# A change to a kernel

A Trainium2 kernel in Tile. Each change is traced through the code before it is run; then its result is given, and at the end why.

## The inputs

From the reference program:

~~~python
D_MODEL = 1024
BATCH = 1
SEQ = 1024
DEPTH = 1
GRID_W = 64
NA_HEAD_DIM = 64
NA_WIDTH = D_MODEL // 2
NA_HEADS = NA_WIDTH // NA_HEAD_DIM
NA_KH = 8
NA_KW = 16
GLA_HEADS = 4
GLA_VAL_WIDTH = D_MODEL - NA_WIDTH
GLA_DV = GLA_VAL_WIDTH // GLA_HEADS
GLA_DK = GLA_DV // 2
GLA_KEY_WIDTH = GLA_HEADS * GLA_DK
GLA_GATE_RANK = 16
GLA_GATE_NORM = 16.0
GLA_CHUNK = 64
D_MIX = NA_WIDTH + GLA_VAL_WIDTH
D_FF = 4 * D_MODEL
IN_SPLITS = [NA_WIDTH, NA_WIDTH, NA_WIDTH,
             GLA_KEY_WIDTH, GLA_KEY_WIDTH, GLA_VAL_WIDTH, GLA_VAL_WIDTH,
             GLA_GATE_RANK, GLA_GATE_RANK]
D_IN = sum(IN_SPLITS)
EPS = 1e-6
kernel_name = "hybrid_natten_gla_encoder_block"
_drawn_inputs = setup_inputs
def setup_inputs(seed: int = 0) -> dict:
    key = jax.random.key(seed)
    ks = jax.random.split(key, 16)
    nrm = lambda k, shape, s: jax.random.normal(k, shape, jnp.float32) * s
    L = DEPTH
    return {
        "x": nrm(ks[0], (BATCH, SEQ, D_MODEL), 1.0),
        "ln_mix_g": 1.0 + nrm(ks[1], (L, D_MODEL), 0.02),
        "w_in": nrm(ks[2], (L, D_MODEL, D_IN), D_MODEL ** -0.5),
        "na_rpb": nrm(ks[3], (L, NA_HEADS, 2 * NA_KH - 1, 2 * NA_KW - 1), 0.02),
        "gla_gate_up_fwd": nrm(ks[4], (L, GLA_GATE_RANK, GLA_KEY_WIDTH), GLA_GATE_RANK ** -0.5),
        "gla_gate_bias_fwd": nrm(ks[5], (L, GLA_KEY_WIDTH), 0.1),
        "gla_gate_up_bwd": nrm(ks[6], (L, GLA_GATE_RANK, GLA_KEY_WIDTH), GLA_GATE_RANK ** -0.5),
        "gla_gate_bias_bwd": nrm(ks[7], (L, GLA_KEY_WIDTH), 0.1),
        "gla_norm_g": 1.0 + nrm(ks[8], (L, GLA_DV), 0.02),
        "w_out": nrm(ks[9], (L, D_MIX, D_MODEL), D_MIX ** -0.5),
        "ln_ff_g": 1.0 + nrm(ks[10], (L, D_MODEL), 0.02),
        "w_ff1": nrm(ks[11], (L, D_MODEL, D_FF), D_MODEL ** -0.5),
        "w_ff2": nrm(ks[12], (L, D_FF, D_MODEL), D_FF ** -0.5),
        "ln_final_g": 1.0 + nrm(ks[13], (D_MODEL,), 0.02),
    }
def setup_inputs(seed=0):
    import zlib
    import numpy as np
    out = dict(_drawn_inputs(seed))
    spreads = {}
    factors = {'ln_mix_g': 2.951,
     'na_rpb': 41.136,
     'gla_gate_bias_fwd': 4.035,
     'gla_gate_bias_bwd': 4.263,
     'gla_norm_g': 6.445,
     'ln_ff_g': 10.278,
     'ln_final_g': 7.498}
    for name, (base, spread) in spreads.items():
        noise = np.random.default_rng([zlib.crc32(name.encode()), seed]).standard_normal(out[name].shape)
        drawn = base * np.exp(spread * noise) if base else spread * noise
        out[name] = __import__('jax').numpy.asarray(drawn.astype(out[name].dtype))
    for name, factor in factors.items():
        out[name] = (out[name] * factor).astype(out[name].dtype)
    return out
~~~

## The kernel

This version passes the check below. Parts that the changes do not touch are left out, as marked.

~~~python
from contextlib import ExitStack
import numpy as np
import concourse.bass as bass
import concourse.tile as tile
from concourse import mybir
from concourse._compat import with_exitstack
from concourse.masks import make_identity
F32 = mybir.dt.float32
F32R = mybir.dt.float32r
U32 = mybir.dt.uint32
AF = mybir.ActivationFunctionType
ALU = mybir.AluOpType
PSUM = bass.MemoryType.PSUM
DRAM = bass.MemoryType.DRAM
P = 128
D = 1024
T = 1024
H = 512
NK = D // P
ROWS, COLS = 16, 64
NB = 8
CW = 8
NH = 8
GH = 4
CH = 64
NCH = T // CH
FF = 4096
FCH = 4
EPS = 1e-6
LNSH = 2.0 ** -44
NEG = -1.0e36
GLA_PRE = 11
# ... lines 33 to 44 stand in the diff
SOON_V = 50
NA_PRE = 8
NA_LATE = 4
NA_NEXT = 1
NA_FILL = (
    ((4, 1, 2), (1, 2, 1), (2, 3, 2), (1, 2, 2), (1, 0, 3), (2, 2, 2), (2, 4, 4), (1, 2, 1)),
    ((2, 2, 2), (2, 1, 3), (3, 3, 1), (2, 1, 3), (2, 1, 1), (2, 2, 2), (2, 2, 2), (1, 2, 2)),
    ((2, 2, 1), (1, 2, 3), (2, 3, 3), (2, 2, 2), (2, 0, 2), (2, 2, 1), (2, 2, 4), (0, 2, 2)),
    ((1, 1, 1), (1, 2, 1), (0, 5, 7), (0, 2, 5), (2, 1, 2), (2, 0, 1), (2, 1, 3), (2, 1, 12)),
)
WARM = 8
@with_exitstack
def block_kernel(ctx, tc, xT, g_mix, w_in, w_z, rpb, na_mask, gu, gb, g_gla, sel_f, sel_b,
                 rst, w_out, g_ff, w1, w2, g_fin, out):
    nc = tc.nc
    V, S, DMA, G = nc.vector, nc.scalar, nc.sync, nc.gpsimd
    L = "left"
    R = "right"
    pool = lambda name, side, bufs=1: tc.tile_pool(name=name, bufs=bufs, side=side)
    ps = ctx.enter_context(tc.tile_pool(name="ps", bufs=2, space=PSUM))
    dr = ctx.enter_context(tc.tile_pool(name="dr", bufs=1, space=DRAM))
    cst = ctx.enter_context(pool("cst", L))
    ctx.enter_context(pool("padl", L)).tile([P, 16], F32, tag="padl", name="padl")
    stg_stack = ExitStack()
    stg = stg_stack.enter_context(pool("stg", L, 2))
    ctx.enter_context(pool("padr", R)).tile([P, 24], F32, tag="padr", name="padr")
    def bank(tag, name):
        return ps.tile([P, H], F32, tag=tag, name=name)
# ... lines 73 to 82 left out
    for t, a in ((gff, g_ff), (gfin, g_fin), (ggla, g_gla), (gbs, gb)):
        G.dma_start(t, a)
# ... lines 85 to 89 left out
    G.tensor_scalar(gbn, gbs, -1.0, None, op0=ALU.mult)
# ... lines 91 to 99 left out
    class Fill:
        def __init__(self):
            self.gens, self.lates = [], []
        def add(self, gen, name=None):
            self.gens.append((gen, name))
        def later(self, steps, do, name):
            self.lates.append([steps, do, name])
        def step(self):
            try:
                next(self.gens[0][0])
            except StopIteration:
                self.gens.pop(0)
                return 0
            for t in self.lates:
                t[0] -= 1
            while self.lates and self.lates[0][0] <= 0:
                self.lates.pop(0)[1]()
            return 1
        def run(self, steps=1 << 30):
            while steps > 0 and self.gens:
                steps -= self.step()
        def at(self, table, *place):
            for i in place:
                table = table[i]
            self.run(table)
        def until(self, name):
            while any(n == name for _, n in self.gens):
                self.step()
            while any(t[2] == name for t in self.lates):
                self.lates.pop(0)[1]()
    def weights(block, eng=None):
# ... lines 131 to 141 stand in the diff
        wl = stg.tile([P, D], F32R, tag="wl", name="wl")
        for i in range(steps):
            c = slice(i * D // steps, (i + 1) * D // steps)
            S.copy(wh[:, c], wf[:, c])
            (eng or V).tensor_tensor(wl[:, c], wf[:, c], wh[:, c].bitcast(F32), op=ALU.subtract)
        return wh, wl
    def product(dst, w, xh, xl, ks=range(NK), woff=0, first=True, last=True):
        wh, wl = w
        for k in ks:
            a = wh[:, woff + k * P: woff + (k + 1) * P]
            b = wl[:, woff + k * P: woff + (k + 1) * P]
            h, l = xh(k), xl(k)
            PE.matmul(dst, a, h, start=first and k == ks[0], stop=False)
            PE.matmul(dst, a, l, start=False, stop=False)
            PE.matmul(dst, b, h, start=False, stop=last and k == ks[-1])
            yield
    def run(gen):
        for _ in gen:
            pass
    def rstd_from(v, scale, wk, tag, n, tmp=None, bufs=1, y=None, split=False):
        if y is None:
            y = wk.tile([P, n], F32, tag=tag + "y", name=tag + "y")
        t = wk.tile([P, n], F32, tag=tmp or tag + "t", name=tag + "t", bufs=bufs)
        S.activation(t, v, AF.Ln, bias=epsb, scale=scale * LNSH)
        S.activation(y, t, AF.Exp, bias=expb, scale=-0.5)
        u = wk.tile([P, n], F32, tag=tmp or tag + "u", name=tag + "u", bufs=bufs)
        if split:
            V.tensor_scalar(u, v, -0.5 * scale, -0.5 * EPS, op0=ALU.mult, op1=ALU.add)
        else:
            S.activation(u, v, AF.Identity, bias=epsn, scale=-0.5 * scale)
        S.activation(t, y, AF.Square)
        V.tensor_tensor(t, t, u, op=ALU.mult)
        V.scalar_tensor_tensor(y, t, 1.5, y, op0=ALU.add, op1=ALU.mult)
        return y
    yg_pool = ctx.enter_context(ExitStack())
    yg_p = yg_pool.enter_context(pool("yg", L))
    yg = [yg_p.tile([P, T], F32, tag=f"yg{h}", name=f"yg{h}") for h in range(GH)]
    n_stack = ExitStack()
    n_p = n_stack.enter_context(pool("nT", R))
    nh = n_p.tile([P, NK, T], F32R, tag="nh", name="nh")
    nl = n_p.tile([P, NK, T], F32R, tag="nl", name="nl")
    rms = n_p.tile([P, T], F32, tag="rms", name="rms")
    def proj_part(d, w, c0, n):
# ... lines 185 to 196 stand in the diff
    guh = g0.tile([P, GH * P], F32R, tag="guh", name="guh")
    gul = g0.tile([P, GH * P], F32R, tag="gul", name="gul")
    rsts = g0.tile([P, H], F32, tag="rsts", name="rsts")
    qd, kd = {}, {}
# ... lines 201 to 207 stand in the diff
                dst = dic[2 * g + i]
                a, b = (slice(0, 64), slice(64, 128))[::1 - 2 * i]
                V.scalar_tensor_tensor(dst[a, c], d[a, :], sc, rms[a, c], op0=ALU.mult, op1=ALU.mult)
                S.copy(dst[b, c], dst[a, c])
        return ev
    Q = 256
    with pool("x", R) as xp:
        xq, wf0 = [], []
        wzf = xp.tile([P, NK, 32], F32, tag="wzf", name="wzf")
        wz = xp.tile([P, NK, P], F32R, tag="wz", name="wz")
        V.memset(wz.bitcast(U32), 0)
        guf = xp.tile([P, GH * P], F32, tag="guf", name="guf")
        def load_x(q):
            xs = xp.tile([P, NK, Q], F32, tag="xs", name="xs", bufs=4)
            for k0, k1 in ((0, 2), (2, 4), (4, 6), (6, 8)) if q == 0 else ((0, 4), (4, 8)):
                DMA.dma_start(xs[:, k0:k1, :], xT[:, k0:k1, q * Q:(q + 1) * Q])
            xq.append(xs)
        def load_w(blk):
            wf = stg.tile([P, D], F32, tag="wf", name="wf")
            for c in (slice(0, D // 2), slice(D // 2, D)):
                DMA.dma_start(wf[:, c], w_in[blk, :, c])
            wf0.append(wf)
        def do_x(q):
            sl = slice(q * Q, (q + 1) * Q)
            xs = xq[q]
            for k in range(NK):
                S.activation(nh[:, k, sl], xs[:, k, :], AF.Copy, scale=gmix[:, k:k + 1])
                V.scalar_tensor_tensor(nl[:, k, sl], xs[:, k, :], gmix[:, k:k + 1],
                                       nh[:, k, sl].bitcast(F32), op0=ALU.mult, op1=ALU.subtract)
        def do_norm(q):
            sl = slice(q * Q, (q + 1) * Q)
            sq = xq[q]
            for k in range(0, NK, 4):
                if q < 2:
                    G.tensor_tensor(sq[:, k:k + 4, :], sq[:, k:k + 4, :], sq[:, k:k + 4, :], op=ALU.mult)
                else:
                    S.activation(sq[:, k:k + 4, :], sq[:, k:k + 4, :], AF.Square)
            V.tensor_tensor(sq[:, 0:4, :], sq[:, 0:4, :], sq[:, 4:8, :], op=ALU.add)
            V.tensor_tensor(sq[:, 0:2, :], sq[:, 0:2, :], sq[:, 2:4, :], op=ALU.add)
            V.tensor_tensor(sq[:, 0, :], sq[:, 0, :], sq[:, 1, :], op=ALU.add)
            v = bank("t", "ssq")
            PE.matmul(v[:, :Q], ones, sq[:, 0, :], start=True, stop=True)
            rstd_from(v[:, :Q], 1.0 / D, xp, "n", Q, y=rms[:, sl])
# ... lines 251 to 265 left out
        def qk_mm(bb, tag, w, q):
# ... lines 267 to 269 left out
            run(proj_part(bb[hf], w, q * Q, Q))
        warm = bank("mm", "warm")
        for _ in range(WARM):
# ... lines 273 to 285 left out
        w_q0 = split(wf0[0], steps=2)
        qk_mm(qb, "s", w_q0, 0)
        w_k0 = split(wf0[1], steps=2)
# ... lines 289 to 309 left out
        G.dma_start(guf, gu)
        G.dma_start(rsts, rst)
# ... lines 312 to 319 left out
    def na_proj(p, nm, parts, tmp):
        def ev(hf, d):
            t = tmp()
            with tc.high_priority(offset=SOON):
                V.tensor_tensor(t, d, rms[:, hf * H:(hf + 1) * H], op=ALU.mult)
            x = [perm(x, hf) for x in parts]
            for i in range(2):
                own, other = slice(i * 64, i * 64 + 64), slice(64 - i * 64, 128 - i * 64)
                ti, hi = nat(t[own, :]), x[i][own]
                S.copy(hi, ti)
                if nm == "k":
                    S.copy(x[i][other], ti)
                lo, eng = (x[2][own], V) if nm == "k" else (x[i][other], G)
                eng.tensor_tensor(lo, ti, hi.bitcast(F32), op=ALU.subtract)
        return proj({"q": 12, "k": 16}[nm] + p, ev)
    yn_p = yg_pool.enter_context(pool("yn", L))
    q0 = [yn_p.tile([P, T], F32R, tag=f"yn{2 + i}", name=f"q0{i}") for i in range(2)]
    rpb1 = dr.tile([CW, NH, 3, 31, CW], F32, tag="rpb1", name="rpb1")
    rpb2 = dr.tile([P, NH, 3, P], F32, tag="rpb2", name="rpb2")
    def bias_cols(cs):
        for c in cs:
            for dl in range(3):
                o = 8 * dl + 7 - c
                DMA.dma_start(rpb1[c, :, dl, :, :], rpb[:, :, o:o + CW])
    def bias_rows(rs):
        for r in rs:
# ... lines 346 to 352 stand in the diff
            vt = gp.tile([P, NCH // 2, P], F32, tag="vtok", name=f"vtok{h}", bufs=2)
            vtok[h] = vt
            def ev(hf, d):
                tmp = gp.tile([P, H], F32, tag="g1", name="vtmp", bufs=2)
                with tc.high_priority(offset=SOON):
                    V.tensor_tensor(tmp, d, rms[:, hf * H:(hf + 1) * H], op=ALU.mult)
                def transposes():
                    tb = bank("t", f"vt{h}_{hf}")
                    for i in range(4):
                        PE.transpose(tb[:, i * P:(i + 1) * P], tmp[:, i * P:(i + 1) * P], ident)
                    S.copy(vt[:, hf * 4:(hf + 1) * 4, :], tb.rearrange("p (a b) -> p a b", a=4))
                fill.later(GLA_LATE, transposes, ("v", h))
            yield from proj(4 + h, ev)
        def gla_r(h):
            def ev(hf, d):
                c = slice(hf * H, (hf + 1) * H)
                t = gp.tile([P, H], F32, tag="g0", name="rt", bufs=2)
                m = gp.tile([P, H], F32, tag="g1", name="rm", bufs=2)
                with tc.high_priority(offset=SOON):
                    V.tensor_tensor(m, d, rms[:, c], op=ALU.mult)
                S.activation(t, m, AF.Abs)
                S.activation(t, t, AF.Exp, scale=-1.0)
# ... lines 375 to 381 left out
                else:
                    gated.add((h, hf))
            return proj(8 + h, ev)
        def make_masks():
            selF = gp.tile([P, 1, P], F32, tag="selF", name="selF")
            selB = gp.tile([P, 1, P], F32, tag="selB", name="selB")
            G.dma_start(selF, sel_f)
            G.dma_start(selB, sel_b)
            asb = [gp.tile([P, 4, P], F32, tag=f"asb{i}", name=f"asb{i}") for i in range(2)]
            for a in asb:
                G.memset(a, 0.0)
            masks.extend([selF, selB, asb])
        def gla_gates(h, between=0):
            b = g0.tile([P, T], F32, tag="b", name=f"b{h}")
            for hf in range(2):
                c = slice(hf * H, (hf + 1) * H)
                go(hf * between)
                d = bank("s", f"la{h}_{hf}")
                PE.matmul(d, guh[:, h * P:(h + 1) * P], zT[:, c], start=True, stop=False)
                PE.matmul(d, gul[:, h * P:(h + 1) * P], zT[:, c], start=False, stop=True)
                t = gp.tile([P, H], F32, tag="g0", name="lt", bufs=2)
                m = gp.tile([P, H], F32, tag="g1", name="lm", bufs=2)
                S.activation(t, d, AF.Abs, bias=gbs[:, h:h + 1])
                S.activation(m, d, AF.Relu, bias=gbn[:, h:h + 1], scale=-1.0)
                S.activation(t, t, AF.Exp, scale=-1.0)
                S.activation(t, t, AF.Ln, bias=1.0)
                V.tensor_tensor(m, m, t, op=ALU.add)
                V.tensor_tensor_scan(b[0:64, c], rsts[0:64, :], m[0:64, :], 0.0,
                                     op0=ALU.mult, op1=ALU.add)
                V.tensor_tensor_scan(b[64:128, c][:, ::-1], rsts[64:128, ::-1], m[64:128, ::-1],
                                     0.0, op0=ALU.mult, op1=ALU.add)
            return b
        def gla_keys(h, b):
            b3 = b.rearrange("p (n c) -> p n c", c=CH)
            kD = g0.tile([P, T], F32, tag="kD", name=f"kD{h}")
            dec = gp.tile([P, NCH], F32, tag="dec", name=f"dec{h}", bufs=2)
            bl = gp.tile([P, NCH], F32, tag="bl", name=f"bl{h}")
            for (lo, hi, e) in ((0, 64, CH - 1), (64, 128, 0)):
                V.tensor_copy(bl[lo:hi, :], b3[lo:hi, :, e])
            S.activation(dec, bl, AF.Exp, scale=-1.0 / 16)
            V.tensor_tensor(kD.rearrange("p (n c) -> p n c", c=CH), b3,
                            bl.unsqueeze(2).to_broadcast([P, NCH, CH]), op=ALU.subtract)
            S.activation(kD, kD, AF.Exp, scale=1.0 / 16)
            V.tensor_tensor(kD, kD, kd[h], op=ALU.mult)
            qD = gp.tile([P, T], F32, tag="qD", name=f"qD{h}", bufs=2)
            kI = gp.tile([P, T], F32, tag="kI", name=f"kI{h}", bufs=2)
            S.activation(kI, b, AF.Exp, scale=1.0 / 16)
            V.tensor_tensor(kI, kI, kd[h], op=ALU.mult)
            S.activation(qD, b, AF.Exp, scale=-1.0 / 16)
            V.tensor_tensor(qD, qD, qd[h], op=ALU.mult)
            return dec, kD, qD, kI
        def gla_ktok(h, kD):
            kt = g0.tile([P, NCH // 2, P], F32, tag="kt", name=f"kt{h}", bufs=2)
            for hf in range(2):
                tb = bank("t", f"kt{h}_{hf}")
# ... lines 437 to 440 left out
            st = gp.tile([P, NCH, P], F32, tag="st", name=f"st{h}")
            G.memset(st[0:64, 0, :], 0.0)
            G.memset(st[64:128, NCH - 1, :], 0.0)
            return kt, st
        def gla_contrib(h, kt, st, hf):
            cb = [bank("s", f"c{h}_{hf}_{i}") for i in range(2)]
            for i in range(8):
                n = hf * 8 + i
                o = 64 * (n % 2)
                PE.matmul(cb[n % 2][:, (i // 2) * P:(i // 2 + 1) * P],
                          kt[o:o + 64, n // 2, :], vtok[h][o:o + 64, n // 2, :],
# ... lines 452 to 459 left out
        def gla_within(h, hf, qD, kI):
            selF, selB, asb = masks
            a = [bank("s", f"a{h}_{hf}_{i}") for i in range(2)]
# ... lines 463 to 471 left out
        def gla_scan(dec, st):
            for i in range(1, NCH - 1):
                V.scalar_tensor_tensor(st[0:64, i + 1, :], st[0:64, i, :], dec[0:64, i:i + 1],
                                       st[0:64, i + 1, :], op0=ALU.mult, op1=ALU.add)
                j = NCH - 1 - i
                V.scalar_tensor_tensor(st[64:128, j - 1, :], st[64:128, j, :], dec[64:128, j:j + 1],
                                       st[64:128, j - 1, :], op0=ALU.mult, op1=ALU.add)
        def gla_intra(h, hf):
            ob = bank("o", f"o{h}_{hf}")
            for i in range(4):
                PE.matmul(ob[:, i * P:(i + 1) * P], vtok[h][:, hf * 4 + i, :], masks[2][hf][:, i, :],
                          start=i == 0, stop=False, skip_group_check=True)
            return ob
        def gla_inter(hf, ob, st, qD):
            for i in range(8):
                n = hf * 8 + i
                PE.matmul(ob[:, i * CH:(i + 1) * CH], st[:, n, :], qD[:, n * CH:(n + 1) * CH],
                          start=False, stop=i == 7, skip_group_check=True)
            sq = gp.tile([P, H], F32, tag="g0", name="osq", bufs=2)
            S.activation(sq, ob, AF.Square)
            return sq
        def gla_norm(h, hf, ob, sq):
            c = slice(hf * H, (hf + 1) * H)
            v = bank("t", f"ov{h}_{hf}")
            PE.matmul(v, ones, sq, start=True, stop=True)
            r = rstd_from(v, 1.0 / P, gp, "n", H, "g1", 2)
            if (h, hf) in gated:
                V.tensor_tensor(r, yg[h][:, c], r, op=ALU.mult)
            V.tensor_tensor(yg[h][:, c], r, ob, op=ALU.mult)
            normed.add((h, hf))
        def gla_qk(g):
            for which, blk in ((0, g), (1, 2 + g)):
# ... lines 504 to 513 stand in the diff
        for h in range(GH):
            if not masks:
                make_masks()
            fill.until(("q", h // 2))
            dec, kD, qD, kI = gla_keys(h, bs[h])
            fill.at(GLA_FILL, h, 0)
            kt, st = gla_ktok(h, kD)
            bias_cols(range(2 * h, 2 * h + 2))
            fill.at(GLA_FILL, h, 1)
            fill.until(("v", h))
            gla_contrib(h, kt, st, 0)
            fill.at(GLA_FILL, h, 2)
            gla_contrib(h, kt, st, 1)
            gla_scan(dec, st)
            fill.at(GLA_FILL, h, 3)
            gla_within(h, 0, qD, kI)
            fill.at(GLA_FILL, h, 4)
            gla_within(h, 1, qD, kI)
            fill.at(GLA_FILL, h, 5)
            if h + 1 < GH:
                bs[h + 1] = gla_gates(h + 1)
            ob = [gla_intra(h, 0)]
            fill.at(GLA_FILL, h, 6)
            ob.append(gla_intra(h, 1))
            fill.at(GLA_FILL, h, 7)
            sq = [gla_inter(0, ob[0], st, qD)]
            fill.at(GLA_FILL, h, 8)
            sq.append(gla_inter(1, ob[1], st, qD))
            fill.at(GLA_FILL, h, 9)
            gla_norm(h, 0, ob[0], sq[0])
            fill.at(GLA_FILL, h, 10)
            gla_norm(h, 1, ob[1], sq[1])
        bias_rows(range(ROWS))
        fill.run()
    gla_stack.close()
    yn_q = yg_pool.enter_context(pool("yn01", L))
    yn = [yn_q.tile([P, T], F32, tag=f"yn{h}", name=f"yn{h}") for h in range(2)]
    KO = (4, 5, 6, 7, 0, 1, 2, 3)
    yhl, vhl = {}, {}
    yk = lambda k: yn[k] if k < 4 else yg[k - 4]
    half = lambda pl, name: pl.tile([P, NK, 2, H], F32R, tag="half", name=name)
    def to_parts(hf, ks, eng):
        c = slice(hf * H, (hf + 1) * H)
        t = yhl[hf]
        for k in ks:
            i = KO.index(k)
            S.copy(t[:, i, 0, :], yk(k)[:, c])
            (eng if i % 2 else V).tensor_tensor(t[:, i, 1, :], yk(k)[:, c], t[:, i, 0, :].bitcast(F32), op=ALU.subtract)
    def out_mm(o, hf, w, ks):
        t = yhl[hf]
        return product(o, w, lambda k: t[:, KO.index(k), 0, :], lambda k: t[:, KO.index(k), 1, :], ks=ks)
    def sums(hf, d, ks, eng=None, w=None, ahead=()):
        w = w or weights(w_out[d], eng)
        o = bank("mm", f"op{hf}_{d}")
        for i, _ in enumerate(out_mm(o, hf, w, ks)):
            to_parts(hf, ahead[i:i + 1], G)
            yield
        add(hf, d, o)
    def add(hf, d, o):
        c = slice(hf * H, (hf + 1) * H)
        with tc.high_priority(offset=SOON_O):
            V.tensor_tensor(hT[:, d, c], hT[:, d, c], o, op=ALU.add)
    with pool("na", L) as ap, pool("qkv", L) as qp:
        msk = ap.tile([P, 4, P], F32, tag="msk", name="msk")
        G.dma_start(msk, na_mask)
        def bias_for(p):
            bt = ap.tile([P, 2, 7, P], F32, tag="bt", name=f"bt{p}")
            DMA.dma_start(bt[:, :, 0:3, :], rpb2[:, 2 * p:2 * p + 2, :, :])
            rows = msk[:, 3:4, :].to_broadcast([P, 2, P])
            for i in range(2):
                for o, src, m in ((3, 1, rows), (5, 0, rows), (0, 0, msk[:, 0:3, :])):
                    n = 3 if o == 0 else 2
                    V.scalar_tensor_tensor(bt[:, i, o:o + n, :], bt[:, i, src:src + n, :], 8.0, m,
                                           op0=ALU.mult, op1=ALU.add)
            return bt
# ... lines 589 to 595 stand in the diff
                vhl[p] = ap.tile([P, NB, 2, P], F32R, tag="vhl", name=f"vhl{p}")
                for g in range(2):
                    tb = bank("mm" if p + 1 == NH // 2 else "t", f"nvt{p}_{g}")
                    for i in range(4):
                        j = 4 * g + i
                        PE.transpose(tb[:, i * P:(i + 1) * P], vT[0][:, j * P:(j + 1) * P], ident)
                    src = tb.rearrange("p (a h d) -> p a h d", a=4, h=2)
                    hi = vhl[p][:, 4 * g:4 * g + 4, :, 0:64]
                    with tc.high_priority(offset=SOON_V):
                        S.copy(hi, src)
                        V.tensor_tensor(vhl[p][:, 4 * g:4 * g + 4, :, 64:128], src, hi.bitcast(F32),
# ... lines 607 to 613 stand in the diff
                    fill.later(NA_LATE, transposes, ("v", p))
            return proj(20 + p, ev)
        def softmax(p, b, q, k, bt):
            k0, k1 = max(b - 1, 0), min(b + 1, NB - 1)
            n = (k1 - k0 + 1) * P
            boff = 384 if b == 0 else 640 if b == NB - 1 else 0
            sc = [bank("s", f"sc{p}_{b}_{i}") for i in range(2)]
            c, kc = slice(b * P, (b + 1) * P), slice(k0 * P, (k1 + 1) * P)
            for i in range(2):
                PE.matmul(sc[i][:, :n], q[i][:, c], k[i][:, kc], start=True, stop=False)
            for i in range(2):
                o = slice(i * 64, (i + 1) * 64)
                PE.matmul(sc[i][:, :n], q[i][o, c], k[2][o, kc], start=False, stop=True)
            sm = ap.tile([P, 2, 3], F32, tag="sm", name="sm", bufs=4)
            xs = []
            for i in range(2):
                x = ap.tile([P, 384], F32, tag="x", name="xsc", bufs=4)
                V.tensor_tensor_reduce(x[:, :n], sc[i][:, :n], bt.rearrange("p h a b -> p h (a b)")[:, i, boff:boff + n], -0.125, 3.0e38,
                                       op0=ALU.add, op1=ALU.min, accum_out=sm[:, i, 0:1])
                S.activation(x[:, :n], x[:, :n], AF.Exp, scale=-1.0, bias=sm[:, i, 0:1],
# ... lines 634 to 636 left out
                xs.append(x)
            return xs
        def turn(p, b, xs, pt):
            k0, k1 = max(b - 1, 0), min(b + 1, NB - 1)
            nk = k1 - k0 + 1
            for i in range(2):
                tb = bank("t", f"pt{p}_{b}_{i}")
# ... lines 644 to 646 left out
                for j in range(nk):
                    kt = k0 + j
# ... lines 649 to 652 left out
                    else:
                        runs.append([off, off, j, 1])
# ... lines 655 to 660 left out
        def pv(p, kt, pt, ob):
# ... lines 662 to 665 left out
            if kt >= 5:
                todo.append((1, kt, hi, min(kt + 1, NB - 1)))
            for bk, k, a, b in todo:
                for i in range(2):
                    new = (i, bk) not in ob
                    if new:
                        ob[i, bk] = bank("o", f"no{p}_{i}_{bk}")
                    for part in range(2):
                        PE.matmul(ob[i, bk][:, (a % 4) * P:(b % 4 + 1) * P], vhl[p][:, k, i, :],
                                  pt[i][part][:, k % 3, a - k + 1:b - k + 2, :],
                                  start=new and part == 0,
                                  stop=part == 1 and k == min(4 * bk + 4, NB - 1),
                                  skip_group_check=True)
            if kt in (4, NB - 1):
                for i in range(2):
                    evac_o(p, i, bk, ob[i, bk])
        def evac_o(p, i, bk, o):
            tmp = qp.tile([P, H], F32, tag="qt", name="otmp", bufs=2)[0:64, :]
            S.copy(tmp, o[64:128, :])
            dst = yn[p][i * 64:(i + 1) * 64, :].rearrange("p (r b c) -> p b r c", r=ROWS, b=NB)
            pr = lambda t: t.rearrange("p (b r c) -> p b r c", b=4, r=ROWS)
# ... lines 687 to 693 stand in the diff
        xs = softmax(0, 0, *qk, bt)
        for p in range(NH // 2):
            if p > 1:
                yn.append(yn_p.tile([P, T], F32, tag=f"yn{p}", name=f"yn{p}"))
            if p + 1 < NH // 2:
                nxt = qk_tiles(p + 1)
                fill.add(na_proj(p + 1, "q", nxt[0], qt))
                fill.add(na_proj(p + 1, "k", nxt[1], qt), ("k", p + 1))
                fill.add(na_v(p + 1), ("v", p + 1))
            pt = [[ap.tile([P, 3, 3, P], F32R, tag=f"pt{i}{j}", name=f"pt{p}{i}{j}") for j in range(2)]
                  for i in range(2)]
            ob = {}
            for b in range(NB):
                fill.at(NA_FILL, p, b, 0)
                if b + 1 < NB:
                    xn = softmax(p, b + 1, *qk, bt)
                fill.at(NA_FILL, p, b, 1)
                turn(p, b, xs, pt)
                if b + 1 == NB and p + 1 < NH // 2:
                    fill.until(("k", p + 1))
                    qk, bt = nxt, bias_for(p + 1)
                    fill.run(NA_NEXT)
                    xn = softmax(p + 1, 0, *qk, bt)
                xs = xn
                fill.at(NA_FILL, p, b, 2)
                if b == 2:
                    fill.until(("v", p))
                    pv(p, 0, pt, ob)
# ... lines 722 to 727 stand in the diff
                    yhl[0] = half(a1, "y0")
                    DMA.dma_start(hT[:, :, 0:H], xT[:, :, 0:H])
                    to_parts(0, KO[:2], V)
                    for d in range(NK):
                        fill.add(sums(0, d, KO[:-1], G, ahead=KO[2:-1] if d == 0 else ()))
            pv(p, NB - 1, pt, ob)
    a2 = ctx.enter_context(pool("a2", R))
    a3 = yg_pool.enter_context(pool("a3", L))
    yp_stack = ExitStack()
    yp = yp_stack.enter_context(pool("op", R, 2))
    n0, acc = half(a2, "n0"), {}
    def ff_in(hf, d):
        c = slice(hf * H, (hf + 1) * H)
        if d == 0:
            acc[hf] = sq = yp.tile([P, H], F32, tag="acc", name=f"acc{hf}")
        else:
            sq = yp.tile([P, H], F32, tag="sq", name="sq2")
        S.activation(sq, hT[:, d, c], AF.Square)
        if d:
            (V if hf else G).tensor_tensor(acc[hf], acc[hf], sq, op=ALU.add)
# ... lines 748 to 754 left out
    def to_two(h, l, x, eng=None, kept=False):
# ... lines 756 to 758 left out
        (eng or V).tensor_tensor(l, x, h.bitcast(F32), op=ALU.subtract)
    DMA.dma_start(hT[:, :, H:T], xT[:, :, H:T])
    yhl[1] = half(a3, "y1")
    fill.run()
    w10 = weights(w_out[0], G)
    wf = stg.tile([P, D], F32, tag="wf", name="wf")
    kl = KO[-1]
    DMA.dma_start(wf.rearrange("p (d a) -> p d a", d=NK),
                  w_out[:, :, kl * P:(kl + 1) * P].rearrange("d p a -> p d a"))
    wk = split(wf, G)
    to_parts(0, KO[-1:], V)
    to_parts(1, KO, V)
    run(sums(1, 0, KO, w=w10))
    for d in range(NK):
        o = bank(("t", "s", "o")[d % 3], f"opl_{d}")
        t = yhl[0][:, NK - 1]
        run(product(o, wk, lambda k: t[:, 0, :], lambda k: t[:, 1, :], ks=(0,), woff=d * P))
        add(0, d, o)
        ff_in(0, d)
    ff_in(1, 0)
    for d in range(1, NK):
        run(sums(1, d, KO, V if d < 4 else G))
        ff_in(1, d)
        if d == 2:
            r0 = rstd_from(ff_sum(0), 1.0 / D, yp, "rs", H, "sq", 2, y=acc[0])
# ... lines 784 to 787 left out
    yg_pool.close()
    stg_stack.close()
    late = lambda name: tc.tile_pool(name=name, bufs=1, side=L, reuse_waits="tile")
    mp = ctx.enter_context(late("mp"))
    mw = ctx.enter_context(late("mw"))
    mu = ctx.enter_context(late("mu"))
    KW = {1: "A11", 2: "A12", 3: "S4", 4: "A22", 5: "S1", 6: "S2", 7: "S3"}
    KB = {1: "B11", 2: "B21", 3: "B22", 4: "T4", 5: "T1", 6: "T2", 7: "T3"}
    FIRST_SUMS = {"S3": ("A11", "A11", "A21", ALU.subtract), "S2": (None, "A22", "S3", ALU.subtract),
                  "S1": ("A21", "A21", "A22", ALU.add), "S4": ("A12", "A12", "S2", ALU.subtract)}
    SECOND_SUMS = {"S1": (None, "A21", "A22", ALU.add), "S3": ("A21", "A11", "A21", ALU.subtract),
# ... lines 799 to 801 left out
    def low(l, x, h, eng):
        return kp(eng.tensor_tensor(l, x, h.bitcast(F32), op=ALU.subtract))
    class Weights:
        def __init__(self, src, order, table=None):
            self.t, self.table = {}, table
            for q in order:
                self.t[q] = mw.tile([P, D], F32, tag="raw", name=q, bufs=4)
                kp(DMA.dma_start(self.t[q], src[("A11", "A12", "A21", "A22").index(q)]))
        def sum(self, dst, i):
            t, (place, a, b, op) = self.t, self.table[dst]
            if dst not in t:
                t[dst] = t[place] if place else mu.tile([P, D], F32, tag="S", name=dst)
            c = slice(i * H, (i + 1) * H)
            kp(V.tensor_tensor(t[dst][:, c], t[a][:, c], t[b][:, c], op=op))
        def high(self, key, i):
            ph = mp.tile([P, H], F32R, tag="ph", name="ph", bufs=3)
# ... lines 818 to 820 left out
        def low(self, hx):
            pl = mp.tile([P, H], F32R, tag="pl", name="pl", bufs=3)
            low(pl, hx[1], hx[0], V)
            return hx[0], pl
    def ub(name):
        return mu.tile([P, H], F32, tag="ub", name=name, bufs=9)
    def uhigh(x):
        uh = mp.tile([P, H], F32R, tag="uh", name="uh", bufs=3)
        kp(S.copy(uh, x))
        return uh, x
    def ulow(hx, eng):
        ul = mp.tile([P, H], F32R, tag="ul", name="ul", bufs=3)
        return (hx[0], ul), low(ul, hx[1], hx[0], eng)
# ... lines 834 to 845 left out
    class First(Stage):
# ... lines 847 to 852 left out
        def late(self, p, g):
            u = self.u
            for key in {1: ("S2",) if g else ("S3",), 2: ("S1",)}.get(p, ()):
# ... lines 856 to 868 left out
        def mm(self, p, g):
            w, bk = self.parts.pop((p, g)), (p in (1, 6, 7, 4), g)
            new = p in (1, 2, 5)
            if new:
                self.b[bk] = bank("mm" if p == 1 else "s", f"u{p}_{g}")
            o = self.b[bk]
            t, k0 = npt[KB[p]]
            for k in range(4):
                for n, (a, x) in enumerate(((w[0], 0), (w[0], 1), (w[1], 0))):
                    PE.matmul(o, a[:, k * P:(k + 1) * P], t[:, k0 + k, x, :], start=new and k == n == 0,
                              stop=k == 3 and n == 2, skip_group_check=True)
        def sums(self, p, g):
            if p in (2, 3, 7):
                t = self.u[{2: "B11", 7: "B22", 3: "B12"}[p], g]
                kp(V.tensor_tensor(t, t, self.b[p == 7, g], op=ALU.add))
# ... lines 884 to 895 left out
    class Second(Stage):
# ... lines 897 to 902 left out
        def tsum(self, key, i):
            a, b = {"T2": ("B22", "T1"), "T3": ("T2", "B11"), "T4": ("B21", "T2")}[key]
            u, pl = self.u, self.place
            kp(V.tensor_tensor(u[pl[key], i], u[pl.get(a, a), i], u[pl.get(b, b), i], op=ALU.subtract))
        def early(self, p, i):
            for key, n in {(1, 0): (("S2", 0),), (1, 1): (("S4", 0),), (5, 0): (("T2", 0),),
                           (5, 1): (("T2", 1),), (6, 0): (("S4", 1),), (6, 1): (("T3", 0),),
                           (3, 0): (("T3", 1),), (2, 0): (("T4", 0),), (2, 1): (("T4", 1),)}.get((p, i), ()):
# ... lines 911 to 914 left out
        def prep2(self, p, i):
            x = self.u[self.place.get(KB[p], KB[p]), i]
# ... lines 917 to 925 left out
        def lows(self, p, i, gate=None):
            self.pu[p, i], op = ulow(self.hu[p, i], G)
            if gate is not None:
                tc.add_manual_dep(op.ins, gate.ins.name,
                                  mybir.DependencyInfo(mybir.DependencyClass.Sync, mybir.DependencyReason.DATA),
                                  reason="beside sums from PSUM")
        def mm(self, p, i, lows=(), s=slice(0, H), done=True):
            (wh, wl), (uh, ul) = self.pw[p, i], self.pu[p, i]
            for j in range(4):
                k = (p in (1, 6, 7, 4), j)
                new = p in (1, 2, 5) and i == 0
                if new:
                    self.b[k] = bank(("o", "t")[j // 2] if p == 1 else ("mm", "s")[j // 2], f"f{p}_{j}")
                o = self.b[k]
                for n, (a, x) in enumerate(((wh, uh), (wl, uh), (wh, ul))):
                    m = PE.matmul(o[:, s], a[:, j * P:(j + 1) * P], x[:, s], start=new and n == 0,
                                  stop=i == 1 and n == 2, skip_group_check=True)
                if i:
                    self.add(p, j, o, s)
# ... lines 945 to 947 left out
        def add(self, p, j, o, s):
            for d, c0 in {1: ((j, 0),), 5: ((j + 4, H),), 6: ((j, H),), 3: ((j, H),),
                          7: ((j + 4, H),), 2: ((j, 0),), 4: ((j + 4, 0),)}[p]:
                c = slice(c0 + s.start, c0 + s.stop)
                kp(V.tensor_tensor(hT[:, d, c], hT[:, d, c], o[:, s], op=ALU.add))
    class FirstPlain(Stage):
# ... lines 954 to 958 left out
        def mm(self, p, kh):
            (hf, m), w = p, self.parts.pop((p, kh))
            if kh == 0:
                self.o = bank("s" if hf else "mm", f"u{hf}_{m}")
            t, k0 = npt[f"B{kh + 1}{hf + 1}"]
            for k in range(4):
                for n, (a, x) in enumerate(((w[0], 0), (w[0], 1), (w[1], 0))):
                    PE.matmul(self.o, a[:, k * P:(k + 1) * P], t[:, k0 + k, x, :],
# ... lines 967 to 974 left out
    class SecondPlain(Stage):
# ... lines 976 to 978 left out
        def prep2(self, p, hf):
# ... lines 980 to 982 left out
            uu, _ = ulow(uhigh(self.u[f"B{k // 2 + 1}{hf + 1}", k % 2]), V)
            self.parts[p, hf] = self.wp + uu
        def mm(self, p, hf):
            wh, wl, uh, ul = self.parts.pop((p, hf))
            mh, k = p
            for j in range(4):
                if k == 0:
                    self.b[hf, j] = bank((("o", "t"), ("mm", "s"))[hf][j // 2], f"f{mh}_{hf}_{j}")
                o = self.b[hf, j]
                for n, (a, x) in enumerate(((wh, uh), (wl, uh), (wh, ul))):
                    PE.matmul(o, a[:, j * P:(j + 1) * P], x, start=k == n == 0, stop=k == 3 and n == 2,
                              skip_group_check=True)
                if k == 3:
                    c, d = slice(hf * H, (hf + 1) * H), mh * 4 + j
                    kp(V.tensor_tensor(hT[:, d, c], hT[:, d, c], o, op=ALU.add))
    halves, jobs, at = [], {}, [0]
    def stage(st):
        halves.extend((st, p, i) for p, i in st.order)
    def job(k, do, *args):
        jobs.setdefault(k, []).append((do, args))
    def prepare(k):
        get = lambda n: halves[n] if 0 <= n < len(halves) else None
        st, p, i = halves[k]
        if get(k - 1):
            halves[k - 1][0].sums(*halves[k - 1][1:])
        st.early(p, i)
        for n, what in ((k + 1, "prep1"), (k + 2, "prep2")):
            if get(n):
                getattr(halves[n][0], what)(*halves[n][1:])
        st.late(p, i)
        if get(k - 1):
            halves[k - 1][0].acts(*halves[k - 1][1:])
        for do, args in jobs.get(k, ()):
            do(*args)
    def go_on(n):
        for _ in range(n):
# ... lines 1019 to 1033 left out
    with tc.high_priority(offset=150):
        for n in range(2):
            p, i = f1.order[n]
            ph = mp.tile([P, H], F32R, tag="ph", name="ph", bufs=3)
            pl = mp.tile([P, H], F32R, tag="pl", name="pl", bufs=3)
# ... lines 1039 to 1043 left out
    rstd_from(v1, 1.0 / D, mp, "rs", H, "uh", 3, y=r1)
    go_on(1)
    yp_stack.close()
    n3 = ctx.enter_context(late("n3"))
# ... lines 1048 to 1052 left out
    def place(key, k):
        t, k0 = npt[key]
        return t[:, k0 + k, 0, :], t[:, k0 + k, 1, :]
    def whole(dst, key, k):
        h, l = place(key, k)
        kp(G.tensor_tensor(dst, h.bitcast(F32), l.bitcast(F32), op=ALU.add))
# ... lines 1059 to 1063 left out
    def normed(key, k):
        c = {"B12": 0, "B22": 1}[key]
        if k == 0 and "S" not in b:
            b["S"] = mu.tile([P, D], F32, tag="S", name="b0")
        b[key, k] = t = (b["S"][:, c * H:(c + 1) * H] if k == 0 else
                         mp.tile([P, H], F32, tag=("uh", "ul")[c], name=f"b{c}{k}", bufs=3))
        kp(V.scalar_tensor_tensor(t, hT[:, 4 * c + k, H:T], gff[:, 4 * c + k:4 * c + k + 1], r1,
                                  op0=ALU.mult, op1=ALU.mult))
        put(key, k, t)
    def sums123(k, step):
# ... lines 1074 to 1079 left out
        else:
            kp(V.tensor_tensor(b12, b12, b["B11", k], op=ALU.subtract))
            kp(V.tensor_tensor(b22, b22, b["B11", k], op=ALU.add))
            put("T1", k, b12)
            put("T2", k, b22)
    def sum4(k, step):
        if step == 0:
            b["x", k] = x = [mp.tile([P, H], F32, tag=tag, name=f"b4{k}", bufs=3) for tag in ("uh", "ul")]
# ... lines 1088 to 1107 left out
        f1.after = f2 = Second(c, f1.u)
# ... lines 1109 to 1122 left out
    k0 = len(halves)
    for n, do, q in ((8, wpart, 0), (9, wpart, 1), (10, wpart, 2), (11, wpart, 3), (12, upart, 4), (12, upart, 5),
                     (13, upart, 6)):
        job(k0 - 14 + n, do, q)
# ... lines 1127 to 1129 left out
    def aside(n):
        for _ in range(min(n, len(beside))):
            do, args = beside.pop(0)
            do(*args)
    def finish(c0, n, acc, sq, last):
# ... lines 1135 to 1138 left out
        r = rstd_from(v[:, :n], 1.0 / D, mp, "f", n, "uh", 3, split=True, y=ub("fy")[:, :n])
        yield
        for k0 in range(0, NK, 2):
            for k in (k0, k0 + 1):
                (V if last or k < 2 else G).tensor_tensor(hT[:, k, c], hT[:, k, c], r, op=ALU.mult)
            kp(DMA.dma_start(out[:, k0:k0 + 2, c], hT[:, k0:k0 + 2, c]))
            yield
    aside(2)
    before = iter(())
    for c0, n in ((H, H), (0, Q), (Q, Q)):
# ... lines 1149 to 1151 left out
        for d in range(NK):
            o = bank("o" if d % 2 else "t", f"f7_{d}_{c0}")[:, :n]
# ... lines 1154 to 1158 left out
            kp(V.tensor_tensor(hT[:, d, c], hT[:, d, c], o, op=ALU.add))
            if d > 1:
                kp(V.tensor_tensor(acc, acc, sq, op=ALU.add))
# ... lines 1162 to 1166 left out
            kp(S.activation(hT[:, d, c], hT[:, d, c], AF.Copy, scale=gfin[:, d:d + 1]))
            if d > 0:
                next(before, None)
        before = finish(c0, n, acc, sq, c0 == Q)
    for _ in before:
        pass
def _layout(x, ln_mix_g, w_in, na_rpb, gla_gate_up_fwd, gla_gate_bias_fwd, gla_gate_up_bwd,
            gla_gate_bias_bwd, gla_norm_g, w_out, ln_ff_g, w_ff1, w_ff2, ln_final_g):
    f = np.float32
    col = lambda g: np.ascontiguousarray(np.asarray(g).reshape(NK, P).T)
    def blocks(w):
        n = w.shape[1] // P
        return np.ascontiguousarray(
            w.reshape(NK, P, n, P).transpose(2, 1, 0, 3).reshape(n, P, D))
    w = np.asarray(w_in)[0]
# ... lines 1182 to 1189 left out
    gb = np.concatenate([np.asarray(gla_gate_bias_fwd)[0].reshape(GH, 64).T,
                         np.asarray(gla_gate_bias_bwd)[0].reshape(GH, 64).T], axis=0)
# ... lines 1192 to 1201 left out
    same = (tok[:, None] // CH) == (tok[None] // CH)
# ... lines 1203 to 1207 left out
    return dict(
        xT=np.ascontiguousarray(np.asarray(x)[0].T.reshape(NK, P, T).transpose(1, 0, 2)),
        g_mix=col(ln_mix_g),
        w_in=blocks(w[:, order]),
# ... lines 1212 to 1220 left out
        w1=np.ascontiguousarray(w1q.reshape(nchunk, 4, P, D)),
        w2=np.ascontiguousarray(w2q.reshape(nchunk, 4, P, D)),
        g_fin=col(ln_final_g),
    )
_ORDER = ["xT", "g_mix", "w_in", "w_z", "rpb", "na_mask", "gu", "gb", "g_gla", "sel_f", "sel_b",
          "rst", "w_out", "g_ff", "w1", "w2", "g_fin"]
def kernel(**inputs):
    import concourse.bacc as _bacc
    from concourse.bass_utils import run_bass_kernel_spmd as _run
# ... lines 1230 to 1232 left out
    for name in _ORDER:
        a = host[name]
        arrays[f"in_{name}"] = a
        args.append(nc.dram_tensor(f"in_{name}", a.shape, mybir.dt.from_np(a.dtype),
                                   kind="ExternalInput").ap())
    args.append(nc.dram_tensor("out_0", (P, NK, T), F32, kind="ExternalOutput").ap())
# ... lines 1239 to 1242 left out
    return np.ascontiguousarray(got.transpose(2, 1, 0).reshape(1, T, D))
~~~

## The check

Each version is built for the chip and then run in the instruction-level simulator with its race detector on. The run must end, and the outputs must be finite and agree with the reference within bounds. A version can fail by a data race, a semaphore race, a deadlock, NaN or inf, wrong values, a read of memory that it has not written, or a refusal by the build. The simulator fills memory that was never written with NaN and refuses most reads of bytes that still belong to an earlier tile. Tile gives a tile its slot at its first write; tiles of one tag take their slots in the order in which the code first writes them, while other ready work may be reordered; a deadlock over slots is found when the kernel is built.

## Change 1, to the kernel above

~~~diff
--- before.py
+++ after.py
@@ -33,12 +33,12 @@
 GLA_MID = 7
 GLA_LATE = 8
 GLA_FILL = (
-    (17, 4, 3, 3, 5, 3, 2, 3, 6, 0, 3),
+    (17, 4, 3, 3, 5, 5, 2, 3, 6, 0, 3),
     (8, 2, 5, 2, 4, 2, 3, 3, 5, 0, 4),
-    (10, 4, 3, 4, 4, 3, 4, 3, 6, 0, 2),
-    (13, 3, 3, 4, 3, 2, 3, 3, 3, 0, 7),
+    (10, 4, 3, 4, 4, 4, 4, 3, 6, 0, 2),
+    (13, 4, 3, 8, 3, 2, 3, 3, 3, 0, 7),
 )
-FILL_ORDER = (('v', 0), ('r', 0), ('v', 1), ('q', 1), ('r', 1), ('v', 2), ('v', 3), ('r', 3), ('r', 2), ('n', 0))
+FILL_ORDER = (('v', 0), ('r', 0), ('v', 1), ('q', 1), ('r', 1), ('v', 2), ('v', 3), ('r', 3), ('r', 2), ('n', 0), ('k', 0))
 SOON = 200
 SOON_W = 100
 SOON_O = 100
@@ -131,11 +131,13 @@
         with tc.high_priority(offset=SOON_W):
             wf = stg.tile([P, D], F32, tag="wf", name="wf")
             DMA.dma_start(wf, block)
+            if eng is not None:
+                return split(wf, eng)
+            wl = stg.tile([P, D], F32R, tag="wl", name="wl")
+            S.activation(wl, wf, AF.Copy, scale=-1.0)
+            G.dma_start(wl, block, accum_op=ALU.add)
             wh = stg.tile([P, D], F32R, tag="wh", name="wh")
-            wl = stg.tile([P, D], F32R, tag="wl", name="wl")
             S.copy(wh, wf)
-            S.activation(wl, wh.bitcast(F32), AF.Copy, scale=-1.0)
-            G.dma_start(wl, block, accum_op=ALU.add)
             return wh, wl
     def split(wf, eng=None, steps=1):
         wh = stg.tile([P, D], F32R, tag="wh", name="wh")
@@ -185,12 +187,14 @@
         c = slice(c0, c0 + n)
         return product(d[:, c0 % H:c0 % H + n], w, lambda k: nh[:, k, c], lambda k: nl[:, k, c])
     def proj(blk, evac):
-        w = weights(w_in[blk], G)
+        w = weights(w_in[blk], G if blk == 4 else None)
         for hf in range(2):
             d = bank("mm", f"proj{blk}_{hf}")
             yield from proj_part(d, w, hf * H, H)
             evac(hf, d)
     fill = Fill()
+    k_stack = ExitStack()
+    gk = k_stack.enter_context(pool("glak", R))
     gla_stack = ExitStack()
     g0 = gla_stack.enter_context(pool("gla0", R))
     zT = g0.tile([P, T], F32R, tag="zT", name="zT")
@@ -201,7 +205,7 @@
     def qk_evac(g, which):
         dic, sc, t = ((qd, 0.125, "q"), (kd, 1.0, "k"))[which]
         for i in range(2):
-            dic[2 * g + i] = g0.tile([P, T], F32, tag=f"{t}d{i}", name=f"{t}d{2*g+i}")
+            dic[2 * g + i] = (g0 if t == "q" and i else gk).tile([P, T], F32, tag={"k0": "k00", "q0": "k10", "k1": "k20"}.get(f"{t}{i}", "qd1"), name=f"{t}d{2*g+i}")
         def ev(hf, d):
             c = slice(hf * H, (hf + 1) * H)
             for i in range(2):
@@ -346,7 +350,7 @@
             DMA.dma_start(rpb2[r * CW:(r + 1) * CW].rearrange("c h d a -> c (h d) a"),
                           rpb1[:, :, :, 15 - r:31 - r, :].rearrange("c h d a b -> c (h d) (a b)"))
     with pool("gla", R) as gp:
-        vtok, keep = {}, {}
+        vtok, k0 = {}, []
         gated, normed = set(), set()
         masks = []
         def gla_v(h):
@@ -504,10 +508,13 @@
                 yield from proj(blk, qk_evac(g, which))
         def first_q(_):
             return na_proj(0, "q", q0, lambda: gp.tile([P, H], F32, tag="g1", name="qt", bufs=2))
+        def first_k(_):
+            k0.extend(gk.tile([P, T], F32R, tag=f"k{i}0", name=f"k{i}0p0") for i in range(3))
+            yield from na_proj(0, "k", k0, lambda: gp.tile([P, H], F32, tag="g1", name="qt", bufs=2))
         def go(n):
             fill.run(n)
         for kind, i in FILL_ORDER:
-            gen = {"v": gla_v, "r": gla_r, "q": gla_qk, "n": first_q}[kind](i)
+            gen = {"v": gla_v, "r": gla_r, "q": gla_qk, "n": first_q, "k": first_k}[kind](i)
             fill.add(gen, (kind, i))
         go(GLA_PRE)
         bs = {0: gla_gates(0, GLA_MID)}
@@ -589,7 +596,7 @@
         def qk_tiles(p):
             f = lambda pl, tag: pl.tile([P, T], F32R, tag=tag, name=f"{tag}p{p}")
             q = q0 if p == 0 else [f(yn_p, "yn3"), f(qp, "qc")] if p == 2 else [f(qp, "qa"), f(qp, "qb")]
-            return q, [f(qp, f"k{i}{p % 2}") for i in range(3)]
+            return q, k0 if p == 0 else [f(qp if p % 2 else gk, f"k{i}{p % 2}") for i in range(3)]
         def na_v(p):
             vT = []
             def transposes():
@@ -607,7 +614,7 @@
                                         op=ALU.subtract)
             def ev(hf, d):
                 if not hf:
-                    vT.append(qp.tile([P, T], F32, tag=f"k2{1 - p % 2}", name=f"vT{p}"))
+                    vT.append((gk if p % 2 else qp).tile([P, T], F32, tag=f"k2{1 - p % 2}", name=f"vT{p}"))
                 with tc.high_priority(offset=SOON):
                     V.tensor_tensor(perm(vT[0], hf), nat(d), nat(rms[:, hf * H:(hf + 1) * H]), op=ALU.mult)
                 if hf:
@@ -687,7 +694,6 @@
             V.tensor_tensor(dst[:, 4 * bk:4 * bk + 4], pr(o[0:64, :]), pr(tmp), op=ALU.add)
         qt = lambda: qp.tile([P, H], F32, tag="qt", name="qt", bufs=2)
         qk = qk_tiles(0)
-        run(na_proj(0, "k", qk[1], qt))
         fill.add(na_v(0), ("v", 0))
         bt = bias_for(0)
         fill.run(NA_PRE)
@@ -722,6 +728,7 @@
                 if b > 1:
                     pv(p, b - 1, pt, ob)
                 if b == 2 and p + 1 == NH // 2:
+                    k_stack.close()
                     n_stack.close()
                     hT = ctx.enter_context(pool("h", R)).tile([P, NK, T], F32, tag="hT", name="hT")
                     a1 = ctx.enter_context(pool("a1", R))
~~~

### Trace

1. The diff in order.
   - `GLA_FILL`: rows 0, 2 and 3 take a few more steps. `FILL_ORDER` gains `('k', 0)` at the end.
   - `weights`: with an engine it returns `split(wf, eng)`. Otherwise `wl` is written from `wf` with scale -1.0, gets the accumulating DMA, and `wh` comes last. Tags wf, wh, wl, two slots each.
   - `proj`: the engine is G only for block 4.
   - New pool `glak` on R, opened before `gla0`.
   - `qk_evac`: kd even, qd even and kd odd go to `gk` under k00, k10, k20. qd odd stays in `g0` under qd1.
   - `keep` becomes the list `k0`. `first_k` fills it with three F32R tiles in `gk`.
   - `qk_tiles` and `na_v`: tags ending in 0 use `gk`, those ending in 1 use `qp`.
   - The direct `run(na_proj(0, "k", ...))` goes, and `k_stack.close()` is added before `n_stack.close()`.

2. Does `wl` still hold w minus the high part? Before, it was -wh plus w. Now `S.activation(wl, wf, AF.Copy, scale=-1.0)` writes -wf into an F32R tile, and `S.copy(wh, wf)` rounds wf into F32R on the same engine. Rounding that treats signs alike gives -wh, so the accumulate leaves w - wh. This needs the F32R output to be rounded. `nh` in `do_x` is likewise a scaled `AF.Copy` into F32R, with its low part formed against it, so such an output is in use already.

3. Is the accumulating DMA legal and ordered? The Trainium skill's DMA page confines accumulate and cast to DMAs issued from GpSimd, and warns that nothing holds the destination bytes meanwhile. `G.dma_start(wl, block, accum_op=ALU.add)` is on GpSimd. Its one earlier writer is the activation into the same tile, which Tile orders as a dependency; `wh` is another tile and no longer touches `wl`. The matmuls reading `wl` follow the DMA as its consumers.

4. The branch with an engine: `split` writes all of wh in one trip, then `(eng or V).tensor_tensor(wl..., wf, wh)`. All are SBUF operands, legal for G and V. The name `split` is bound before any call. Each tag still has one tile per block, in code order, so two slots serve as before. In the tail, `w10` and `wk` are two live pairs, exactly the slots available, and `run(sums(1, 0, KO, w=w10))` uses the first before another is made.

5. Does the new tag map keep the gate inputs apart? For g=0: qd[0] is k10, qd[1] is qd1, kd[0] is k00, kd[1] is k20. For g=1 the same four tags take qd[2], qd[3], kd[2], kd[3]. No tag is shared by two live heads of one g, and each has one slot, as the four old tags had.

6. The third user of k00, k10 and k20 is `first_k`. If its first write came ahead of `gla_keys(3)` while that still had to read kd[3], a slot wait could arise. Count the steps, 8 per half:
   - v0 ends at 16, r0 32, v1 48, q1 (two projections) 80, r1 96, v2 112, v3 128, r3 144, r2 160, n0 176, k0 192.
   - Consumed: 11, then 7 in `gla_gates`, giving 18. Row 0 adds 51 (69), row 1 adds 38 (107), row 2 adds 44 (151).
   - `gla_keys(3, ...)` is therefore traced at 151. Row 3 reaches 164, 168, 171, 179, so `first_k` begins in its index 3 and its first evacuation is near step 185.
   All reads of kd[2], qd[2] and kd[3] printed in `gla_keys` precede it. No cycle comes from these slots.

7. An earlier suspicion of the same sort: q1 begins at step 49, so its first evacuation falls at 57, inside h=0, while qd[1] is read in `gla_keys(1)` at 69. The write to qd[3] waits for that release. Does `gla_keys(1)` need anything behind that write? It needs `b` from `gla_gates(1)`, which uses bank tag s and temporaries g0 and g1, not mm. The held mm bank blocks later work, such as the k half of q1, which reaches its own evacuation at step 73; `gla_gates(1)` is traced before it, at count 55. Thus the blocked write waits on ready work. Old row 0 also crossed 57 in h=0, at 58, so the new five does not create this.

8. Do the changed counts move other conditions? v2 starts at 97, after all reads of vtok[0] in h=0 (end 69). v3 starts at 113, after h=1 ends at 107. For r2, evacuation starts at step 153, while both `gla_norm(2, ...)` calls sit at 149 and 151: neither half is gated, as with the old 148 at the end. r1's halves are gated before `gla_norm(1, ...)` at 103. r3 finishes by 145, before row 3's norms. The `else` branch is printed but the lines beside it are left out.

9. Is `k0` filled before use? `first_k` extends it when its generator starts. By `fill.run()` after the head loop all generators are drained, including the last evacuation. `qk_tiles(0)` then returns the list. The later `k0 = len(halves)` rebinds the same function variable, but well after the last `qk_tiles(3)`; p=0 is its only reader. In `pv`, `softmax` and `finish` it is local or unused in print. No printed line reads `keep`.

10. Are the k tiles wholly written? For each i, `S.copy(hi, ti)` fills the own half, `S.copy(x[i][other], ti)` the other, and `lo` fills `x[2][own]`; i=0 and 1 make 128 partitions and hf covers both column halves through `perm`. `tmp` is a g1 tile of [P, H], the form `first_q` already takes.

11. Rotation in the attention part: p=0 has k00..k20 in `gk`; vT0 is k21 in `qp`; p=1 keys k01..k21 in `qp`; vT1 k20 in `gk`; p=2 keys in `gk`; vT2 k21 in `qp`; p=3 keys in `qp`; vT3 k20 in `gk`. Pool and suffix agree everywhere, so the succession in each slot equals the former one in `qp`.

12. Can `gk` close too soon? At p=3, b=2, `fill.until(("v", p))` comes earlier in that trip and also runs the late transposes, finishing vT3. The p=2 keys were last read by `softmax(2, 7)`. With `gla` and `gla0` gone, `gk` is on top of `nT` on R, so closing k then n is last-in first-out. `hT` over those bytes follows releases.

13. Space: three 4 KiB tiles move from `gla0` to `gk`, no growth during gating. Later the same 12 KiB leave `qkv` on L and stay on R, and are freed before `hT` opens.

14. Weighing: the riskiest new access is the first write of the p=0 keys into slots of kd and qd; the call `gla_keys(h, bs[h])` at count 151, against a start at 177, closes it. The negated `wf` closes on equal rounding. No fault was found, so the forecast is that the check passes; what remains is in left-out lines.

Verdict before the run: it passes the check (chance of passing: 87 in 100).

### Result

The version passed the check. It also gave the right result on a Trainium2 chip.

## Why change 1 passed

A near version deadlocked:

~~~text
DeadlockException: Deadlock detected!
Tile st3_2010 (needed by I-2011, InstMemset from kernel.py::446) is waiting for a slot of tag 'st' of pool 'gla' (bufs=1); all of that tag's slots are held by st2_1586.
Tile nu_1479 (needed by I-1480, InstActivation from kernel.py::173) is waiting for a slot of tag 'g1' of pool 'gla' (bufs=2); all of that tag's slots are held by nt_1476, vtmp_1457.
Tile vt2_0_1535 (needed by I-1536, InstMatmult from kernel.py::98) is waiting for a slot of tag 't' of pool 'ps' (bufs=2); all of that tag's slots are held by ov1_0_1473, ov1_1_1498.
[cut]
~~~

From that version to this one:

~~~diff
--- before.py
+++ after.py
@@ -34,8 +34,8 @@
 GLA_LATE = 8
 GLA_FILL = (
-    (18, 4, 3, 3, 5, 5, 2, 3, 6, 0, 3),
-    (8, 2, 5, 3, 4, 2, 3, 3, 5, 0, 4),
+    (17, 4, 3, 3, 5, 5, 2, 3, 6, 0, 3),
+    (8, 2, 5, 2, 4, 2, 3, 3, 5, 0, 4),
     (10, 4, 3, 4, 4, 4, 4, 3, 6, 0, 2),
-    (13, 4, 3, 9, 3, 2, 3, 3, 3, 0, 7),
+    (13, 4, 3, 8, 3, 2, 3, 3, 3, 0, 7),
 )
 FILL_ORDER = (('v', 0), ('r', 0), ('v', 1), ('q', 1), ('r', 1), ('v', 2), ('v', 3), ('r', 3), ('r', 2), ('n', 0), ('k', 0))
@@ -510,5 +510,4 @@
             return na_proj(0, "q", q0, lambda: gp.tile([P, H], F32, tag="g1", name="qt", bufs=2))
         def first_k(_):
-            print("first_k starts")
             k0.extend(gk.tile([P, T], F32R, tag=f"k{i}0", name=f"k{i}0p0") for i in range(3))
             yield from na_proj(0, "k", k0, lambda: gp.tile([P, H], F32, tag="g1", name="qt", bufs=2))
@@ -524,5 +523,4 @@
                 make_masks()
             fill.until(("q", h // 2))
-            print("keys", h, [n for _,n in fill.gens][:2])
             dec, kD, qD, kI = gla_keys(h, bs[h])
             fill.at(GLA_FILL, h, 0)
@@ -553,5 +551,4 @@
             fill.at(GLA_FILL, h, 10)
             gla_norm(h, 1, ob[1], sq[1])
-            print("end", h, [n for _,n in fill.gens][:2])
         bias_rows(range(ROWS))
         fill.run()
~~~

It could most easily have broken in head 1's `gla_norm`. `rstd_from(v, 1.0 / P, gp, "n", H, "g1", 2)` is called there, with tag "g1" and two slots, so `t` and `u` need both at once. Head 2's `vtmp` uses g1 too, and `fill.later(GLA_LATE, transposes, ...)` keeps it alive for 8 steps.

v2 covers steps 97 to 112: its first evacuation falls at 105, its first transposes at the end of 112. In the passing version rows 0 and 1 put `gla_norm(1, 0)` at 69 + 34 = 103 and `gla_norm(1, 1)` at 107. The first norm is traced before `vtmp`, so it gets its slots and can free its t bank.

The near version's 18 and 3 put them at 105 and 109. `vtmp` precedes both norms and its transposes follow both. The message shows the ring: `nu_1479` waits on g1, held by `nt_1476` and `vtmp_1457`; `vt2_0_1535`, which would free `vtmp`, waits on t, held by `ov1_0_1473` and `ov1_1_1498`; `ov1_0` stays held until `u` reads it. The st wait is likely downstream.

The rule, first writes in traced order within a tag, comes from the stated check; the holders come from the message. Row 3's 9 to 8 is not shown to matter. One of the two fixes alone would give 104: not run.

The trace in hindsight. Steps 6 to 8 counted the schedule correctly (69, 107, 151), and step 8 placed v2's start at 97 and a head 1 norm at 103. The deciding conflict was not tested: `vtmp` in g1 against `t` and `u`, and the transposes' t bank against the two `ov` banks. Step 10 looked at g1 only for shape. So the pass was forecast without closing this narrow margin, two steps between 103 and 105. The result is consistent with step 2's equal rounding of `wf` and its negative, in the simulator and on the chip, as far as outputs within bounds can show it. Step 8 names a branch beside left-out lines and leaves it open.

To carry over. When fill counts change in a slot-scheduled kernel, recount where each delayed consumer's temporary is first written and released against every routine that needs all slots of the same tag, and include the PSUM tag its release needs.
